# A change to a kernel

A Trainium2 kernel in Tile. Each change is traced through the code before it is run; then its result is given, and at the end why.

## The inputs

From the reference program:

~~~python
D_MODEL = 1024
BATCH = 1
SEQ = 4096
DEPTH = 1
N_MIXERS = 4
EPS = 1e-6
NEG = -1e30
BIG = 1e30
T5_BUCKETS = 32
T5_MAX_DIST = 128
ATTN_HEADS = 16
HEAD_DIM = D_MODEL // ATTN_HEADS
KV_HEADS = 4
GQA = ATTN_HEADS // KV_HEADS
Q_BLOCK = 128
SWA_WINDOW = 128
RWKV_HEAD = 64
RWKV_HEADS = D_MODEL // RWKV_HEAD
RWKV_LORA_W = 64
RWKV_LORA_A = 64
RWKV_GN_EPS = 64e-5
NSA_CMP_LEN = 32
NSA_CMP_STRIDE = 16
NSA_CMP_HIDDEN = 128
NSA_SEL_LEN = 64
NSA_TOPK = 16
NSA_WINDOW = 512
NSA_SEL_QCHUNK = 64
LRU_WIDTH = 1280
LRU_BLOCKS = 16
LRU_BLOCK = LRU_WIDTH // LRU_BLOCKS
LRU_C = 8.0
CONV_WIDTH = 4
kernel_name = "hybrid_swa_rwkv7_nsa_rglru_trunk"
~~~

The reference program's inputs, by name, type and shape:

~~~text
x: float32 [1, 4096, 1024]
t5_table: float32 [32, 16]
norm_g: float32 [1, 1024]
final_g: float32 [1024]
a_w_in: float32 [1, 1024, 2560]
a_sinks: float32 [1, 16]
a_w_out: float32 [1, 1024, 1024]
b_mu: float32 [0, 6, 1024]
b_w_in: float32 [0, 1024, 4096]
b_w0: float32 [0, 1024]
b_w1: float32 [0, 1024, 64]
b_w2: float32 [0, 64, 1024]
b_a0: float32 [0, 1024]
b_a1: float32 [0, 1024, 64]
b_a2: float32 [0, 64, 1024]
b_k_k: float32 [0, 1024]
b_k_a: float32 [0, 1024]
b_r_k: float32 [0, 16, 64]
b_lnx_w: float32 [0, 1024]
b_lnx_b: float32 [0, 1024]
b_w_out: float32 [0, 1024, 1024]
c_w_in: float32 [0, 1024, 3632]
c_cmp_pos_k: float32 [0, 32, 64]
c_cmp_k_w1: float32 [0, 2048, 128]
c_cmp_k_w2: float32 [0, 128, 64]
c_cmp_pos_v: float32 [0, 32, 64]
c_cmp_v_w1: float32 [0, 2048, 128]
c_cmp_v_w2: float32 [0, 128, 64]
c_w_out: float32 [0, 1024, 1024]
d_w_in: float32 [0, 1024, 2560]
d_conv_w: float32 [0, 4, 1280]
d_conv_b: float32 [0, 1280]
d_gate_a_w: float32 [0, 16, 80, 80]
d_gate_a_b: float32 [0, 1280]
d_gate_x_w: float32 [0, 16, 80, 80]
d_gate_x_b: float32 [0, 1280]
d_lambda: float32 [0, 1280]
d_w_out: float32 [0, 1280, 1024]
~~~

## The kernel

This version passes the check below.

~~~python
import math
from contextlib import ExitStack
import numpy as np
import concourse.bass as bass
import concourse.tile as tile
from concourse import mybir
from concourse._compat import with_exitstack
F32 = mybir.dt.float32
F16 = mybir.dt.float16
I32 = mybir.dt.int32
AF = mybir.ActivationFunctionType
OP = mybir.AluOpType
AX = mybir.AxisListType
T = 4096
D = 1024
H = 16
G = 4
HD = 64
P = 128
KC = D // P
TB = 256
NTB = T // TB
WIN = 128
BUCKETS = 32
MAX_DIST = 128
EPS = 1e-6
BIG = 1e34
SX = 2.0 ** 6
SW = 2.0 ** 6
SQ = 2.0 ** 4
SP = 2.0 ** 10
SY = 2.0 ** 2
SO = 2.0 ** 8
PROJ = SX * SW
SCORE = SQ * SQ * math.sqrt(HD)
YS = SY / (SQ * SP * 2.0 * PROJ)
def one_hot_buckets():
    exact = BUCKETS // 2
    hot = np.zeros((BUCKETS, 2 * WIN), np.float32)
    for y in range(2 * WIN):
        d = (WIN - 1 - y) % WIN
        b = d
        if d >= exact:
            b = exact + int(math.log(d / exact) / math.log(MAX_DIST / exact) * (BUCKETS - exact))
            b = min(b, BUCKETS - 1)
        hot[b, y] = 1.0
    return hot
@with_exitstack
def tile_swa_block(ctx, tc, x, xt, t5, norm_g, final_g, w_q, w_kv, w_z, sinks, w_out, hot, out):
    nc = tc.nc
    NQ, NKV = H * HD, G * HD
    const = ctx.enter_context(tc.tile_pool(name="const", bufs=1))
    work = ctx.enter_context(tc.tile_pool(name="work", bufs=1))
    start = ExitStack()
    ramp = start.enter_context(tc.tile_pool(name="ramp", bufs=1))
    pools = {}
    def open_attn():
        start.close()
        pools["attn"] = ctx.enter_context(tc.tile_pool(name="attn", bufs=1, reuse_waits="tile"))
    def atile(shape, dt, tag, bufs):
        return pools["attn"].tile(shape, dt, tag=tag, name=tag, bufs=bufs)
    psum = ctx.enter_context(tc.tile_pool(name="psum", bufs=1, space=bass.MemoryType.PSUM))
    dram = ctx.enter_context(tc.tile_pool(name="dram", bufs=1, space=bass.MemoryType.DRAM))
    def ps(tag, bufs=1, shape=(P, 512), dt=F32):
        return psum.tile(list(shape), dt, tag=tag, name=tag, bufs=bufs)
    gs = const.tile([P, KC], F32, name="gs")
    mhalf = const.tile([P, 1], F32, name="mhalf")
    nc.vector.memset(mhalf, -0.5)
    warm = const.tile([P, 1], F32, name="warm")
    nc.scalar.activation(warm, mhalf, AF.Square)
    xin, xf = {}, {}
    def load_xin(tb):
        xi = work.tile([P, 2, D], F32, tag="xin", name="xin", bufs=1)
        for t in range(2):
            xin[tb, t] = xi[:, t, :]
            r0 = tb * TB + t * P
            nc.sync.dma_start(xin[tb, t], x[r0:r0 + P, :])
    def load_xf(tb):
        for i in range(2):
            xf[tb, i] = work.tile([P, 4, TB], F32, tag="xf", name="xf", bufs=2)
            nc.sync.dma_start(xf[tb, i], xt[tb, :, 4 * i:4 * i + 4, :])
    def load_kv(kc):
        st = work.tile([P, 512], F32, tag=("q00", "q01", "q10", "q11", "z00", "z01", "z10", "z11")[kc], name="wst",
                       bufs=1)
        nc.sync.dma_start(st, w_kv[kc * P:(kc + 1) * P, :])
        return st
    load_xin(0)
    load_xf(0)
    nc.scalar.dma_start(gs, norm_g.rearrange("(c p) -> p c", p=P))
    kv = [load_kv(kc) for kc in range(KC)]
    th = const.tile([BUCKETS, H], F32, name="th")
    nc.scalar.dma_start(th, t5)
    hb = work.tile([BUCKETS, 2 * WIN], F32, tag="mc", name="hb", bufs=4)
    nc.scalar.dma_start(hb, hot)
    s1 = const.tile([P, H], F32, name="s1")
    nc.scalar.dma_start(s1, bass.AP(tensor=sinks.tensor, offset=sinks.offset, ap=[[0, P], [1, H]]))
    ORDER = (("11", "X"), ("s1", "Z"), ("s2", "X"), ("12", "W"), ("s3", "X"), ("s4", "Z"), ("22", "X"))
    LEFT = ("11", "s1", "s2", "12", "s3", "s4", "22")
    RIGHT = ("11", "t1", "t2", "21", "t3", "22", "t4")
    PLAIN = {"q": 2, "z": 3, "o": 3}
    POOLED = ("22",)
    BLOCKS = ("11", "12", "21", "22")
    STATIC = 90
    ZBLOCKS = (7, 9, 2, 3)
    OBLOCKS = (16, 16, 24, 33)
    PAIRS_BY = {0: (1, 4, 2, 3), 1: (2, 2, 2, 1), 2: (3, 1, 0, 2)}
    QSUMS_IN, FIFTH_IN, SPREAD_IN, XLOAD = 5, 12, 8, 6
    SUMS = {"q": (14, 19, 25, 38), "z": (41, 52, 53, 55), "o": (60, 69, 73, 76)}
    FIFTH = 5
    HOME = {"11": 0, "21": 1, "22": 2, "12": 3}
    wq = [const.tile([P, 4, 2, 512], F16, name=f"wq{n}") for n in range(4)]
    wkv = const.tile([P, KC, 2, 512], F16, name="wkv")
    wqs = {n: dram.tile([P, 4, 2, 512], F16, name=f"wqs{n}") for n in (1, 2, 4, 5, 6)}
    wzs = {n: dram.tile([P, 4, 2, 512], F16, name=f"wzs{n}") for n in set(LEFT) | set(BLOCKS)}
    wos = {n: dram.tile([P, 4, 2, 512], F16, name=f"wos{n}") for n in set(RIGHT) | set(BLOCKS)}
    stored = {}
    def store(where, w, c=None):
        stored[id(where)] = stored.get(id(where), 0) + (4 if c is None else 1)
        nc.scalar.dma_start(where if c is None else where[:, c], w)
    def split(hi, lo, f, scale):
        nc.scalar.activation(hi, f, AF.Copy, scale=scale)
        nc.vector.scalar_tensor_tensor(lo, f, scale, hi, op0=OP.mult, op1=OP.subtract)
    def split_pool(hi, lo, f, scale):
        nc.gpsimd.tensor_tensor(f, f, scale.to_broadcast([P, 512]), op=OP.mult)
        nc.gpsimd.tensor_copy(hi, f)
        nc.gpsimd.tensor_tensor(lo, f, hi, op=OP.subtract)
    def load_pair(w, c, st):
        for j in range(2):
            nc.sync.dma_start(st[:, j, :], w[(4 * j + c) * P:(4 * j + c + 1) * P, :])
        return st
    def factor(name, left, st):
        def blk(i, j):
            return st[:, j - 1, (i - 1) * 512:i * 512] if left else st[:, i - 1, (j - 1) * 512:j * 512]
        if name[0] not in "st":
            return blk(int(name[0]), int(name[1]))
        dst, l, r, op = {"s1": ((2, 1), (2, 1), (2, 2), OP.add), "s2": ((1, 1), (2, 1), (1, 1), OP.subtract),
                         "s3": ((2, 2), (2, 2), (1, 1), OP.subtract), "s4": ((1, 2), (1, 2), (1, 1), OP.subtract),
                         "t1": ((1, 2), (1, 2), (1, 1), OP.subtract), "t2": ((2, 2), (2, 2), (1, 2), OP.subtract),
                         "t3": ((1, 1), (2, 2), (1, 1), OP.subtract), "t4": ((2, 1), (2, 1), (2, 2), OP.subtract)}[name]
        nc.gpsimd.tensor_tensor(blk(*dst), blk(*l), blk(*r), op=op)
        return blk(*dst)
    def g_of(name, left, c):
        return gs[:, 4 * int(name[1]) - 4 + c:4 * int(name[1]) - 3 + c] if left else SO
    def to_dram(where, c, f, scale):
        w = work.tile([P, 2, 512], F16, tag="op", name="wsp", bufs=4)
        split(w[:, 0], w[:, 1], f, scale)
        store(where, w, c)
    def plain_q(name, c, st):
        w = wq[HOME[name]]
        split(w[:, c, 0], w[:, c, 1], factor(name, True, st), g_of(name, True, c))
    def plain_z(name, raw):
        w = work.tile([P, 4, 2, 512], F16, tag="ws", name="ws", bufs=4)
        for c in range(4):
            (split_pool if name in POOLED else split)(w[:, c, 0], w[:, c, 1], factor(name, True, raw[c]),
                                                      g_of(name, True, c))
        WS["z", name] = w
        store(wzs[name], w)
    def plain_o(c):
        st = load_pair(w_out, c, atile([P, 2, D], F32, "r", 1))
        for name in BLOCKS:
            to_dram(wos[name], c, factor(name, False, st), SO)
    def sums(s, w, c, left, to):
        keep = []
        def load():
            keep.append(load_pair(w, c, work.tile([P, 2, D], F32, tag="stage", name="wst", bufs=1)))
        def scale(j):
            nc.scalar.activation(keep[0][:, j, :], keep[0][:, j, :], AF.Copy, scale=gs[:, 4 * j + c:4 * j + c + 1])
        at("load", s, load)
        if left:
            for j in range(2):
                at("high", s + 3, scale, j)
        for i, (n, name) in enumerate((n, name) for n, name in enumerate(LEFT if left else RIGHT) if name[0] in "st"):
            at("sum", s + 4 + i // 2, lambda name=name: keep.append(factor(name, left, keep[0])))
            at_split(s + 5 + i // 2, lambda n=n, name=name, i=i: to(s + 5 + i // 2, n, name, c, keep[1 + i]))
    def sum_to(s, where, c, f, scale):
        w = work.tile([P, 2, 512], F16, tag="wsp", name="wsp", bufs=3)
        nc.scalar.activation(w[:, 0], f, AF.Copy, scale=scale)
        at("turn", s + 1, lambda: store(where, w, c))
        return lambda: nc.vector.scalar_tensor_tensor(w[:, 1], f, scale, w[:, 0], op0=OP.mult, op1=OP.subtract)
    def sum_q(s, n, name, c, f):
        return sum_to(s, wqs[n], c, f, 1.0)
    def sum_z(s, n, name, c, f):
        return sum_to(s, wzs[name], c, f, 1.0)
    def sum_o(s, n, name, c, f):
        return sum_to(s, wos[name], c, f, SO)
    ji = work.tile([P, 512], I32, tag="mc", name="ji", bufs=4)[:, :P]
    nc.gpsimd.iota(ji, pattern=[[1, P]], base=0, channel_multiplier=-1)
    ident = const.tile([P, P], F32, name="ident")
    nc.vector.tensor_scalar(ident, ji, 0.0, None, op0=OP.is_equal)
    own_m = const.tile([P, P], F16, name="own_m")
    nc.vector.tensor_scalar(own_m, ji, 0.0, None, op0=OP.is_ge)
    ij = work.tile([P, 512], I32, tag="mc", name="ij", bufs=4)[:, :HD]
    for a in range(2):
        nc.gpsimd.iota(ij[a * HD:(a + 1) * HD], pattern=[[-1, HD]], base=0, channel_multiplier=1)
    sel = const.tile([P, HD], I32, name="sel")
    nc.vector.tensor_scalar(sel, ij, 0.0, None, op0=OP.is_ge)
    pre = work.tile([P, 4, P], F32, tag="xt4", name="pre", bufs=1)
    nc.vector.memset(pre[:, 0, HD:], -BIG)
    nc.vector.memset(pre[:, 1, :HD], 0.0)
    for r in range(2):
        nc.vector.tensor_scalar(pre[:, r, r * HD:(r + 1) * HD], ij, 0.0, -BIG, op0=OP.is_lt, op1=OP.mult)
    nc.vector.tensor_scalar(gs, gs, SW, None, op0=OP.mult)
    xs = {}
    sq = {}
    def x_square(tb, t):
        sq[tb, t] = work.tile([P, 1], F32, tag="rs", name="rs", bufs=2)
        nc.scalar.activation(xin[tb, t], xin[tb, t], AF.Square, accum_out=sq[tb, t])
    def power(s, scale, eps, tag):
        ms = work.tile([P, 1], F32, tag=tag + "ms", name="ms", bufs=2)
        nc.vector.tensor_scalar(ms, s, scale, eps, op0=OP.mult, op1=OP.add)
        rr = work.tile([P, 1], F32, tag=tag + "rr", name="rr", bufs=2)
        nc.gpsimd.tensor_tensor(rr, ms, mhalf, op=OP.pow)
        return rr
    def x_factor(tb):
        for t in range(2):
            xs[tb, t] = power(sq.pop((tb, t)), 1.0 / (D * SX * SX), EPS / (SX * SX), "x")
    rows = {}
    def x_row(tb):
        p = ps("tp", 2)[:, 0:TB]
        for t in range(2):
            nc.tensor.transpose(p[:, t * P:(t + 1) * P], xs[tb, t].to_broadcast([P, P]), ident)
        rows[tb] = p
    def x_scale(tb, i):
        f = xf[tb, i]
        nc.vector.tensor_tensor(f, f, rows[tb][:, None, :].to_broadcast([P, 4, TB]), op=OP.mult)
    XB, XS = {}, {}
    def x_split(tb, i):
        d = work.tile([P, 4, 2, TB], F16, tag=f"xb{i}", name="xb", bufs=1)
        nc.scalar.activation(d[:, :, 0, :], xf[tb, i], AF.Copy)
        XB[tb, i] = d
        return lambda: nc.vector.tensor_tensor(d[:, :, 1, :], xf[tb, i], d[:, :, 0, :], op=OP.subtract)
    def x_blk(tb, i, j):
        return xf[tb, i - 1][:, :, (j - 1) * P:j * P]
    SUM = {"t1": ((1, 2), (1, 2), (1, 1)), "t2": ((1, 2), (2, 2), (1, 2)),
           "t3": ((1, 1), (1, 2), (1, 1)), "t4": ((2, 1), (2, 1), (1, 2))}
    def x_sum(tb, n):
        dst, l, r = (x_blk(tb, *b) for b in SUM[n])
        nc.gpsimd.tensor_tensor(dst, l, r, op=OP.subtract)
    def x_sum_split(tb, n):
        s = x_blk(tb, *SUM[n][0])
        d = work.tile([P, 4, 2, P], F16, tag=f"x{n}", name="xs", bufs=1)
        nc.scalar.activation(d[:, :, 0, :], s, AF.Copy)
        XS[tb, n] = d
        return lambda: nc.vector.tensor_tensor(d[:, :, 1, :], s, d[:, :, 0, :], op=OP.subtract)
    PASSES = ((0, 0), (0, 1), (1, 0))
    def right_x(tb, name, kc, xi):
        if name[0] == "t":
            return XS[tb, name][:, kc, xi, :]
        i, t = int(name[0]) - 1, int(name[1]) - 1
        return XB[tb, i][:, kc, xi, t * P:(t + 1) * P]
    WS = {}
    def load_s(key, name, src):
        assert stored[id(src)] == 4, name
        WS[key, name] = work.tile([P, 4, 2, 512], F16, tag="ws", name="ws", bufs=4)
        nc.sync.dma_start(WS[key, name], src)
    def stream(key, name):
        return lambda kc, wi: WS[key, name][:, kc, wi, :]
    def left_q(name):
        n = LEFT.index(name)
        return (lambda kc, wi: wq[n][:, kc, wi, :]) if n < len(wq) else stream("q", name)
    def load_fifth():
        w = work.tile([P, 4, 2, 512], F16, tag="stage", name="wq4", bufs=1)
        assert stored[id(wqs[4])] == 4
        nc.sync.dma_start(w, wqs[4])
        wq.append(w)
    def load_q(n):
        assert stored[id(wqs[n])] == 4, n
        nc.sync.dma_start(wq[n], wqs[n])
    def left_q_plain(name):
        return lambda kc, wi: wq[HOME[name]][:, kc, wi, :]
    def left_z(name):
        return stream("z", name)
    def product_t(tb, left, right, p, place, fresh):
        for c in range(4):
            k = 0
            for kc in range(4):
                for wi, xi in PASSES:
                    nc.tensor.matmul(place(p, c), left(kc, wi)[:, c * P:(c + 1) * P], right_x(tb, right, kc, xi),
                                     start=fresh and c == 0 and k == 0, stop=c == 3 and k == 11,
                                     skip_group_check=not fresh)
                    k += 1
    def place_q(p, c):
        return p.rearrange("p (b s c i) -> p b c s i", b=2, s=2, c=2)[:, c // 2, c % 2]
    def place_z(p, c):
        return p[:, c * P:(c + 1) * P]
    def xx(tb, xi, kc):
        return XB[tb, kc // 4][:, kc % 4, xi, :]
    def proj_k(tb, gp, p):
        k = 0
        for kc in range(KC):
            for wi, xi in PASSES:
                nc.tensor.matmul(p[:, gp * TB:(gp + 1) * TB], wkv[:, kc, wi, gp * P:(gp + 1) * P], xx(tb, xi, kc),
                                 start=k == 0, stop=k == 23)
                k += 1
    Q, V, Z = {}, {}, {}
    K = const.tile([P, 2, 2, 2, P + TB], F16, name="K")
    nc.vector.memset(K[:, :, :, :, TB:], 0.0)
    def copy_m(p, scale):
        m = work.tile([P, 512], F32, tag="mc", name="mc", bufs=4)
        nc.scalar.activation(m, p, AF.Copy, scale=scale)
        return m
    def add_m(p, m):
        c = work.tile([P, 512], F32, tag="cc", name="cc", bufs=2)
        nc.vector.tensor_tensor(c, p, m, op=OP.add)
        return c
    def add_mm(a, b):
        c = work.tile([P, 512], F32, tag="cc", name="cc", bufs=2)
        nc.gpsimd.tensor_tensor(c, a, b, op=OP.add)
        return c
    def done_q(tb, gp, t, f):
        q = work.tile([P, 2, 512], F16, tag=f"q{gp}{t}", name="q", bufs=1)
        half = [slice(e * HD, (e + 1) * HD) for e in range(2)]
        for e in range(2):
            nc.scalar.activation(q[half[e], e], f[half[e]], AF.Copy, scale=SQ / PROJ)
        Q[tb, gp, t] = q
        def low():
            for e in range(2):
                nc.vector.scalar_tensor_tensor(q[half[1 - e], e], f[half[e]], SQ / PROJ, q[half[e], e], op0=OP.mult,
                                               op1=OP.subtract)
        return low
    keys_of = []
    def shift_k(tb):
        keys_of.clear()
        nc.vector.tensor_copy(K[:, :, :, :, 0:P], K[:, :, :, :, TB:])
    def evac_k(tb, p):
        keys_of.append(tb)
        pv = p.rearrange("p (g t) -> p g t", g=2)
        half = [slice(e * HD, (e + 1) * HD) for e in range(2)]
        for e in range(2):
            nc.scalar.activation(K[half[e], e, 0, :, P:], pv[half[e]], AF.Copy, scale=SQ / PROJ)
        for e in range(2):
            nc.vector.scalar_tensor_tensor(K[half[e], e, 1, :, P:], pv[half[e]], SQ / PROJ, K[half[e], e, 0, :, P:],
                                           op0=OP.mult, op1=OP.subtract)
        for e in range(2):
            nc.scalar.activation(K[half[1 - e], e, 0, :, P:], K[half[e], e, 0, :, P:], AF.Copy)
        def low():
            for e in range(2):
                nc.vector.tensor_copy(K[half[1 - e], e, 1, :, P:], K[half[e], e, 1, :, P:])
        return low
    def first_kv():
        pk, pv = bank(("k", 0), "a"), bank(("v", 0), "b")
        n = 0
        for kc in range(KC):
            for wi, xi in PASSES:
                for a in range(2):
                    nc.tensor.matmul(pk[:, a * TB:(a + 1) * TB], wkv[:, kc, wi, a * P:(a + 1) * P], xx(0, xi, kc),
                                     start=n == 0, stop=n == 47)
                    nc.tensor.matmul(pv[:, a * TB:(a + 1) * TB], xx(0, xi, kc)[:, a * P:(a + 1) * P],
                                     wkv[:, kc, wi, NKV:], start=n == 0, stop=n == 47)
                    n += 1
    def proj_v(tb, t, p):
        k = 0
        for kc in range(KC):
            for wi, xi in PASSES:
                nc.tensor.matmul(p[:, t * TB:(t + 1) * TB], xx(tb, xi, kc)[:, t * P:(t + 1) * P],
                                 wkv[:, kc, wi, NKV:], start=k == 0, stop=k == 23)
                k += 1
    VF, DV = {}, {}
    DF = {}
    def evac_v(tb, p):
        v = work.tile([P, 2, 2, NKV], F16, tag="v", name="v", bufs=2)
        V[tb] = v
        pv = p.rearrange("p (t f) -> p t f", t=2)
        f = work.tile([P, 2, NKV], F32, tag="vf", name="vf", bufs=2)
        VF[tb] = f
        nc.scalar.activation(f, pv, AF.Copy, scale=SQ / PROJ)
        nc.scalar.activation(v[:, :, 0, :], pv, AF.Copy, scale=SQ / PROJ)
        return lambda: nc.vector.tensor_tensor(v[:, :, 1, :], f, v[:, :, 0, :], op=OP.subtract)
    def diff_v(tb):
        f = VF[tb]
        d = work.tile([P, 2, NKV], F32, tag="mc", name="df", bufs=4)
        if tb:
            nc.gpsimd.tensor_tensor(d[:, 0], f[:, 0], VF[tb - 1][:, 1], op=OP.subtract)
        else:
            nc.gpsimd.tensor_copy(d[:, 0], f[:, 0])
        nc.gpsimd.tensor_tensor(d[:, 1], f[:, 1], f[:, 0], op=OP.subtract)
        DF[tb] = d
    def split_dv(tb):
        d = DF.pop(tb)
        dv = work.tile([P, 2, 2, NKV], F16, tag="dv", name="dv", bufs=1)
        DV[tb] = dv
        nc.scalar.activation(dv[:, :, 0, :], d, AF.Copy)
        return lambda: nc.vector.tensor_tensor(dv[:, :, 1, :], d, dv[:, :, 0, :], op=OP.subtract)
    def done_z(tb, gp, t, f):
        z = work.tile([P, 512], F32, tag=f"z{gp}{t}", name="z", bufs=1)
        nc.scalar.activation(z, f, AF.Tanh, scale=0.5 / PROJ)
        Z[tb, gp, t] = z
        return lambda: nc.vector.scalar_tensor_tensor(z, z, 1.0, f, op0=OP.add, op1=OP.mult)
    bias = const.tile([P, H // 2, HD + P], F32, name="bias")
    sink = const.tile([P, G, 2, 2], F32, name="sink")
    gf = const.tile([P, D], F32, name="gf")
    def bias_rows():
        pe = ps("tp", 2)
        nc.tensor.matmul(pe[:H, :2 * WIN], th, hb, start=True, stop=True)
        return pe
    def make_bias(pe):
        row = work.tile([H, 2 * WIN], F32, tag="cc", name="row", bufs=2)
        nc.vector.tensor_scalar(row, pe[:H, :2 * WIN], SCORE, None, op0=OP.mult)
        COPIES = 16
        scr = dram.tile([H, COPIES, 2 * WIN], F32, name="scr")
        nc.sync.dma_start(scr, row[:, None, :].to_broadcast([H, COPIES, 2 * WIN]))
        def spread():
            for e in range(2):
                for i in range(0, HD, COPIES):
                    src = bass.AP(tensor=scr.tensor, offset=scr.offset + e * COPIES * 2 * WIN + HD - 1 - i,
                                  ap=[[2 * WIN - 1, COPIES], [2 * COPIES * 2 * WIN, H // 2], [1, HD + P]])
                    nc.sync.dma_start(bias[e * HD + i:e * HD + i + COPIES], src)
        s4 = s1.rearrange("p (g c e) -> p g c e", g=G, c=2)
        for e in range(2):
            for r in range(2):
                nc.vector.tensor_scalar(sink[e * HD:(e + 1) * HD, :, r, :], s4[e * HD:(e + 1) * HD, :, :, e], -1.0,
                                        None, op0=OP.mult)
        return spread
    class Pair:
        def __init__(self, tb, gp, t):
            self.tb, self.gp, self.t = tb, gp, t
            self.first = tb == 0 and t == 0
            self.s, self.pt, self.pm, self.c = {}, {}, {}, None
            self.steps = [0, 0]
        def step(self, e, n):
            assert self.steps[e] == n, (self.tb, self.gp, self.t, e, n)
            self.steps[e] = n + 1
        def scores(self, e):
            for r in range(2):
                self.half(e, r)
        def half(self, e, r):
            assert keys_of == [self.tb]
            q = Q[self.tb, self.gp, self.t]
            s = ps("s", 2, (P, 2, 256))
            for hp in range(2):
                lhs = q[:, e, (2 * hp + r) * P:(2 * hp + r + 1) * P]
                for hl in range(2):
                    k = K[:, e, hl, self.gp]
                    if r == 0:
                        rhs = k[:, self.t * P:self.t * P + 3 * HD]
                    else:
                        a = k[:, self.t * P + 3 * HD:self.t * P + 4 * HD]
                        rhs = bass.AP(tensor=a.tensor, offset=a.offset, ap=[a.ap[0], [-HD, 3], [1, HD]])
                    nc.tensor.matmul(s[:, hp, 0:3 * HD], lhs, rhs, start=hl == 0, stop=hl == 1)
            self.s[e, r] = s
        def post(self, e):
            self.step(e, 0)
            g = 2 * self.gp + e
            if not self.c:
                self.c = atile([P, 8, P + 1], F32, "c", 2)
                self.m = work.tile([P, 8], F32, tag="m", name="m", bufs=3)
                self.l = work.tile([P, 8], F32, tag="l", name="l", bufs=3)
                sk = sink[:, 2 * self.gp:2 * self.gp + 2].rearrange("p g r c -> p (g r c)")
                nc.gpsimd.tensor_copy(self.c[:, :, P], sk)
            for r in range(2):
                s = self.s.pop((e, r))
                dst, src = s[:, :, 0:HD], s[:, :, 2 * HD:3 * HD]
                if r:
                    dst, src = src, dst
                nc.vector.copy_predicated(dst, sel[:, None, :].to_broadcast([P, 2, HD]), src)
                for hp in range(2):
                    u = 4 * e + 2 * r + hp
                    b = bias[:, 2 * g + hp, (1 - r) * HD:(1 - r) * HD + P]
                    sv = s[:, hp, r * HD:r * HD + P]
                    cu = self.c[:, u, :P]
                    if self.first:
                        nc.vector.tensor_tensor(cu, sv, b, op=OP.add)
                        sv, b = cu, pre[:, r, :]
                    nc.vector.tensor_tensor_reduce(out=cu, in0=sv, in1=b, scale=-1.0 / SCORE,
                                                   scalar=sink[:, g, r, hp:hp + 1], op0=OP.add, op1=OP.min,
                                                   accum_out=self.m[:, u:u + 1])
        def exps(self, e):
            self.step(e, 1)
            for u in range(4 * e, 4 * e + 4):
                cu = self.c[:, u, :]
                nc.scalar.activation(cu, cu, AF.Exp, bias=self.m[:, u:u + 1], scale=-1.0,
                                     accum_out=self.l[:, u:u + 1])
        def normalise(self, e):
            self.step(e, 2)
            rl = work.tile([P, 4], F32, tag="rl", name="rl", bufs=3)
            nc.vector.reciprocal(rl, self.l[:, 4 * e:4 * e + 4])
            cu = self.c[:, 4 * e:4 * e + 4, :P]
            nc.vector.tensor_tensor(cu, cu, rl[:, :, None].to_broadcast([P, 4, P]), op=OP.mult)
        def turn(self, e):
            self.step(e, 3)
            p = ps("tp", 2)
            pv = p.rearrange("p (h q) -> p h q", h=4)
            for u in range(4):
                r, hp = divmod(u, 2)
                nc.tensor.transpose(pv[:, 2 * hp:2 * hp + 2, r * HD:(r + 1) * HD], self.c[:, 4 * e + u, :P], ident)
            w = atile([P, 2, 512], F16, f"pt{e}", 1)
            m = atile([P, 2, 512], F16, f"pm{e}", 1)
            self.pt[e], self.pm[e] = w, m
            nc.scalar.activation(w[:, 0], p, AF.Copy, scale=SP)
            def low():
                nc.vector.scalar_tensor_tensor(w[:, 1], p, SP, w[:, 0], op0=OP.mult, op1=OP.subtract)
                nc.vector.tensor_tensor(m.rearrange("p l (h q) -> p (l h) q", h=4),
                                        w.rearrange("p l (h q) -> p (l h) q", h=4),
                                        own_m[:, None, :].to_broadcast([P, 8, P]), op=OP.mult)
            return low
        def values(self):
            o = ps("o")
            tb, t = self.tb, self.t
            if self.first:
                todo = [(self.pm, V[tb], 0)]
            else:
                todo = [(self.pt, V[tb] if t else V[tb - 1], 1 - t), (self.pm, DV[tb], t)]
            n = 3 * len(todo)
            k = 0
            for w, v, vt in todo:
                for vi, pi in PASSES:
                    for e in range(2):
                        g = 2 * self.gp + e
                        nc.tensor.matmul(o[e * HD:(e + 1) * HD, :], v[:, vt, vi, g * HD:(g + 1) * HD], w[e][:, pi],
                                         start=k == 0, stop=k == n - 1)
                    k += 1
            self.o = o
        def gate(self):
            y = atile([P, 512], F32, f"y{self.gp}{self.t}", 1)
            nc.vector.scalar_tensor_tensor(y, self.o, YS, Z[self.tb, self.gp, self.t], op0=OP.mult, op1=OP.mult)
            Y[self.tb, self.t, self.gp] = y
    Y = {}
    R = {}
    def load_r(tb):
        r = (atile([P, 2, D], F32, "r", 1) if tb < NTB - 1 else
             work.tile([P, 2, D], F32, tag="xin", name="xin", bufs=1))
        for t in range(2):
            R[tb, t] = r[:, t, :]
            r0 = tb * TB + t * P
            nc.sync.dma_start(R[tb, t], x[r0:r0 + P, :])
    YO = {}
    YSUM = {"s1": ((1, 0), (1, 0), (1, 1), OP.add), "s2": ((1, 0), (1, 0), (0, 0), OP.subtract),
            "s4": ((0, 1), (0, 1), (1, 0), OP.subtract), "s3": ((1, 0), (1, 1), (1, 0), OP.subtract)}
    def sum_y(tb, name):
        dst, l, r, op = YSUM[name]
        nc.gpsimd.tensor_tensor(Y[(tb, *dst)], Y[(tb, *l)], Y[(tb, *r)], op=op)
    def split_y(tb, name):
        s = Y[(tb, *YSUM[name][0])] if name in YSUM else Y[tb, int(name[0]) - 1, int(name[1]) - 1]
        YO[tb, name] = work.tile([P, 2, 512], F16, tag="op", name="yo", bufs=4)
        yo = YO[tb, name]
        nc.scalar.activation(yo[:, 0], s, AF.Copy)
        return lambda: nc.vector.tensor_tensor(yo[:, 1], s, yo[:, 0], op=OP.subtract)
    def product_o(tb, left, right, p, fresh):
        k = 0
        for c in range(4):
            for wi, yi in PASSES:
                nc.tensor.matmul(p, YO[tb, left][:, yi, c * P:(c + 1) * P], right(c, wi), start=fresh and k == 0,
                                 stop=k == 11, skip_group_check=not fresh)
                k += 1
    def res(tb, t, eh):
        return R[tb, t][:, eh * 512:(eh + 1) * 512]
    CS = 1.0 / (SY * SO)
    def add_p(tb, t, eh, p):
        r = res(tb, t, eh)
        nc.vector.scalar_tensor_tensor(r, p, CS, r, op0=OP.mult, op1=OP.add)
    def add_c(tb, t, eh, m):
        r = res(tb, t, eh)
        nc.gpsimd.tensor_tensor(r, r, m, op=OP.add)
    def out_square(tb, t):
        junk = work.tile([P, D], F16, tag="op", name="junk", bufs=4)
        sq["o", tb, t] = work.tile([P, 1], F32, tag="ss", name="ss", bufs=2)
        nc.scalar.activation(junk, R[tb, t], AF.Square, accum_out=sq["o", tb, t])
    def out_factor(tb, t):
        R[tb, t, "rr"] = power(sq.pop(("o", tb, t)), 1.0 / D, EPS, "o")
    def out_store(tb, t):
        r = R[tb, t]
        nc.vector.scalar_tensor_tensor(r, r, R[tb, t, "rr"], gf, op0=OP.mult, op1=OP.mult)
        r0 = tb * TB + t * P
        nc.sync.dma_start(out[r0:r0 + P, :], r)
    def end_half(tb, t, eh):
        r = res(tb, t, eh)
        junk = work.tile([P, 512], F16, tag="op", name="junk", bufs=4)
        s = work.tile([P, 1], F32, tag="rs", name="es", bufs=2)
        nc.scalar.activation(junk, r, AF.Square, accum_out=s)
        if eh == 0:
            ms = work.tile([P, 1], F32, tag="oms", name="ms", bufs=2)
            nc.vector.tensor_scalar(ms, s, 1.0 / D, EPS, op0=OP.mult, op1=OP.add)
            R["ms", t] = ms
        else:
            ms = work.tile([P, 1], F32, tag="xms", name="ms", bufs=2)
            nc.vector.scalar_tensor_tensor(ms, s, 1.0 / D, R["ms", t], op0=OP.mult, op1=OP.add)
            rr = work.tile([P, 1], F32, tag="orr", name="rr", bufs=2)
            nc.gpsimd.tensor_tensor(rr, ms, mhalf, op=OP.pow)
            R["rr", t] = rr
        nc.vector.tensor_tensor(r, r, gf[:, eh * 512:(eh + 1) * 512], op=OP.mult)
    def end_store(tb, t):
        rr = R["rr", t]
        r0 = tb * TB + t * P
        a, b = res(tb, t, 0), res(tb, t, 1)
        nc.vector.tensor_scalar(a, a, rr, None, op0=OP.mult)
        nc.scalar.activation(b, b, AF.Copy, scale=rr)
        nc.sync.dma_start(out[r0:r0 + P, 0:512], a)
        nc.sync.dma_start(out[r0:r0 + P, 512:], b)
    SLOTS = 25
    total = SLOTS * (NTB + 1) + 30
    PHASES = ("bank", "attn", "sum", "norm", "turn", "high", "move", "low", "soft", "load", "main", "scores")
    work_of = [{n: [] for n in PHASES} for _ in range(total)]
    def at(phase, s, f, *a):
        work_of[s][phase].append(lambda: f(*a))
    def at_two(first, second, s, f, *a):
        rest = []
        at(first, s, lambda: rest.append(f(*a)))
        at(second, s, lambda: rest[0]())
    def at_split(s, f, *a):
        at_two("high", "low", s, f, *a)
    banks = {}
    def bank(key, name):
        banks[key] = ps(f"p{name}")
        return banks[key]
    def filler(slots, key, name, f, evac):
        at("main", slots[0], lambda: f(0, bank(key, name)))
        at("main", slots[1], lambda: f(1, banks[key]))
        at_two("bank", "low", slots[1] + 1, lambda: evac(banks[key]))
    def chain(slots, key, names, f, steps, last_low):
        def go(n):
            b = "XZW".index(ORDER[n][1])
            p = bank((key, b), names[b]) if n in (0, 1, 3) else banks[key, b]
            f(n, p)
        for n, s in enumerate(slots):
            at("main", s, go, n)
            def empty(n=n):
                return steps[n](banks[key, "XZW".index(ORDER[n][1])])
            if n == 6 and last_low:
                at_two("bank", "low", s + 1, empty)
            else:
                at("bank", s + 1, empty)
    def chain_t(S, tb, key, names, left, place, done):
        keep = {}
        k = key
        def copy(name):
            return lambda p: keep.update({name: copy_m(p, 1.0)})
        def add(name, m):
            return lambda p: keep.update({name: add_m(p, keep[m])})
        steps = [copy("m1"), copy("m5"), copy("u2"), add("11", "m1"), copy("u3"), add("12", "u2"),
                 lambda p: done(tb, 1, 0, p)]
        chain(S[k], (key, tb), names,
              lambda n, p: product_t(tb, left(LEFT[n]), RIGHT[n], p, place, n in (0, 1, 3)), steps, True)
        at("sum", S[k + "p22"], lambda: keep.update({"22": add_mm(keep["u3"], keep["m5"])}))
        for gp, t in ((0, 0), (0, 1), (1, 1)):
            at_split(S[f"{k}s{gp + 1}{t + 1}"], lambda gp=gp, t=t: done(tb, gp, t, keep[f"{gp + 1}{t + 1}"]))
    def plain(slots, key, names, f, done):
        for b, (i, j) in enumerate(((1, 1), (1, 2), (2, 1), (2, 2))):
            def go(k, b=b, i=i, j=j):
                if k == 1:
                    bank((key, b), names[b])
                f(i, j, k, banks[key, b], k == 1)
            for k in (1, 2):
                at("main", slots[2 * b + k - 1], go, k)
            def empty(b=b, i=i, j=j):
                return done(i - 1, j - 1, banks[key, b]) or (lambda: None)
            at_two("bank", "low", slots[2 * b + 1] + 1, empty)
    def plain_t(slots, tb, key, names, left, place, done):
        plain(slots, (key, tb), names,
              lambda i, j, k, p, fresh: product_t(tb, left(f"{i}{k}"), f"{k}{j}", p, place, fresh),
              lambda gp, t, p: done(tb, gp, t, p))
    STEADY = {
        "q": (0, 1, 3, 5, 6, 4, 9), "k": (7, 8), "v": (10, 12), "z": (11, 13, 14, 15, 17, 16, 20),
        "o": (43, 44, 46, 48, 49, 47, 52),
        "qplain": (0, 1, 2, 3, 4, 5, 6, 6), "zplain": (11, 13, 14, 15, 16, 17, 20, 20),
        "oplain": (43, 44, 46, 47, 48, 49, 50, 50),
        "qp22": 9, "qs11": 7, "qs12": 6, "qs22": 15, "vd": 14, "dv": 18,
        "zp22": 20, "zs11": 18, "zs12": 29, "zs22": 26,
        "op": (50, 48, 49, 55), "on": (52, 56), "om": (54, 58), "os": (58, 61), "res": 40,
        "ysum": {"s1": 41, "s2": 43, "s4": 44, "s3": 46},
        "ysplit": {"11": 40, "s1": 42, "12": 41, "s2": 44, "s4": 45, "s3": 47, "22": 49},
        "yplain": {"11": 40, "12": 41, "21": 44, "22": 45},
        "pairs": {(0, 0): (10, 11, 14, 20, 22, 12, 13, 17, 18, 20, 25, 27),
                  (1, 0): (16, 17, 21, 22, 27, 18, 21, 23, 24, 26, 29, 31),
                  (0, 1): (22, 23, 25, 26, 33, 24, 25, 28, 29, 32, 36, 38),
                  (1, 1): (26, 28, 30, 35, 37, 29, 30, 33, 35, 37, 39, 40)},
        "xload": 5, "xq": (11, 11), "xm": 12, "xr": 13, "xscale": (14, 14), "xsplit": (16, 19),
        "xsum": {"t1": 17, "t2": 22, "t3": 26, "t4": 27},
        "xsumsplit": {"t1": 19, "t2": 24, "t3": 29, "t4": 28},
    }
    SHORT = (1, 2, 2, 4, 6, 2, 3, 3, 5, 7, 8, 9)
    def moved(pairs, by):
        return {p: tuple(s + d for s in v) for (p, v), d in zip(pairs.items(), by)}
    FIRST = dict(STEADY, k=(0, 1), v=(2, 3), qplain=(4, 5, 6, 7, 8, 9, 10, 10), vd=5, dv=6,
                 zplain=(11, 12, 13, 14, 15, 16, 17, 17), xload=XLOAD)
    LAST_PAIRS = (11, 14, 17, 20)
    LAST_V, LAST_DV, LAST_Z12, LAST_ZP, LAST_Z22 = 17, 18, 19, 21, 23
    LAST_O = (24, 30, 26, 30, 34, 35, 31, 35)
    LAST_Y = (21, 24, 27, 29)
    LAST = dict(STEADY, vd=LAST_V, dv=LAST_DV, zs12=LAST_Z12, zp22=LAST_ZP, zs22=LAST_Z22,
                pairs={p: tuple(s + d for d in SHORT) for p, s in zip(STEADY["pairs"], LAST_PAIRS)},
                oplain=LAST_O, yplain=dict(zip(BLOCKS, LAST_Y)), res=25)
    PLAIN_X = dict(xsplit=(21, 22), xsum={"t1": 22, "t2": 24, "t3": 26, "t4": 27},
                   xsumsplit={"t1": 23, "t2": 25, "t3": 29, "t4": 28})
    NEXT_TO_LAST = dict(STEADY, op=(49, 48, 47, 51), on=(50, 54), om=(51, 55), os=(52, 56))
    def block(tb):
        s0 = SLOTS * tb
        plan = {0: FIRST, NTB - 2: NEXT_TO_LAST, NTB - 1: LAST}.get(tb, STEADY)
        def there(v):
            if isinstance(v, dict):
                return {k: there(a) for k, a in v.items()}
            return tuple(s0 + s for s in v) if isinstance(v, tuple) else s0 + v
        isplain = {n: tb < m for n, m in PLAIN.items()}
        last = tb == NTB - 1
        isplain["o"] |= last
        if tb in PAIRS_BY:
            plan = dict(plan, pairs=moved(plan["pairs"], PAIRS_BY[tb]))
        if isplain["z"]:
            plan = dict(plan, **PLAIN_X)
        S = {k: there(v) for k, v in plan.items()}
        if isplain["q"]:
            plain_t(S["qplain"], tb, "q", "cabc" if tb == 0 else "abca", left_q_plain, place_q, done_q)
        else:
            for n in range(4 if tb < FIFTH else 5, 7):
                at("load", S["q"][n] - 4, load_s, "q", LEFT[n], wqs[n])
            chain_t(S, tb, "q", "abc", left_q, place_q, done_q)
        if tb:
            at("attn", S["k"][1], shift_k, tb)
            filler(S["k"], ("k", tb), "b", lambda a, p: proj_k(tb, a, p), lambda p: evac_k(tb, p))
            filler(S["v"], ("v", tb), "c", lambda a, p: proj_v(tb, a, p), lambda p: evac_v(tb, p))
        at("sum", S["vd"], diff_v, tb)
        at_split(S["dv"], split_dv, tb)
        if isplain["z"]:
            slots = S["zplain"]
            for b, s in zip(BLOCKS, (slots[0] - 4, slots[0] - 3, slots[4] - 4, slots[5] - 4)):
                if tb:
                    at("load", s, load_s, "z", b, wzs[b])
            plain_t(slots, tb, "z", "abca" if tb == 0 else "baba", left_z, place_z, done_z)
        else:
            for n, s in enumerate(S["z"]):
                at("load", s - 4, load_s, "z", LEFT[n], wzs[LEFT[n]])
            chain_t(S, tb, "z", "bac", left_z, place_z, done_z)
        for (gp, t), (sc0, po0, ex0, no0, tu0, sc1, po1, ex1, no1, tu1, va, ga) in S["pairs"].items():
            pr = Pair(tb, gp, t)
            for e, (sc, po, ex, no, tu) in enumerate(((sc0, po0, ex0, no0, tu0), (sc1, po1, ex1, no1, tu1))):
                at("scores", sc, pr.scores, e)
                at("attn", po, pr.post, e)
                at("soft", ex, pr.exps, e)
                at("norm", no, pr.normalise, e)
                at_two("turn", "low", tu, pr.turn, e)
            at("attn", va, pr.values)
            at("attn", ga, pr.gate)
        if isplain["o"]:
            slots = S["oplain"]
            for s, n, b in sorted((s, n, ("11", "21", "12", "22")[n % 4]) for n, s in enumerate(slots)):
                at("load", s - 4, load_s, ("o", n), b, wos[b])
            for b, s in S["yplain"].items():
                at_split(s, split_y, tb, b)
            plain(slots, ("o", tb), "bacb" if last else "cbac" if tb + 1 < PLAIN["z"] else "cabc",
                  lambda i, j, k, p, fresh: product_o(tb, f"{i}{k}", stream(("o", 4 * i + 2 * j + k - 7), f"{k}{j}"), p,
                                                      fresh),
                  lambda t, eh, p: (add_p(tb, t, eh, p), end_half(tb, t, eh) if last else None)[1])
        else:
            for n, s in enumerate(S["o"]):
                at("load", s - 4, load_s, "o", RIGHT[n], wos[RIGHT[n]])
            for n, s in S["ysum"].items():
                at("sum", s, sum_y, tb, n)
            for n, s in S["ysplit"].items():
                at_split(s, split_y, tb, n)
            keep = {}
            def copy(name):
                return lambda p: keep.update({name: copy_m(p, CS)})
            steps = [copy(0), copy(1), copy(2), lambda p: add_p(tb, 0, 0, p), copy(3), lambda p: add_p(tb, 0, 1, p),
                     lambda p: add_p(tb, 1, 0, p)]
            chain(S["o"], ("o", tb), "cab", lambda n, p: product_o(tb, LEFT[n], stream("o", RIGHT[n]), p, n in (0, 1, 3)),
                  steps, False)
            for i, (t, eh) in enumerate(((0, 0), (1, 1), (0, 1), (1, 1))):
                at("sum", S["op"][i], lambda i=i, t=t, eh=eh: add_c(tb, t, eh, keep[i]))
        at("load", S["res"], load_r, tb)
        for t in range(2):
            if last:
                at("soft", S["oplain"][4 * t + 3] + 1, end_store, tb, t)
                continue
            at("soft", S["on"][t], out_square, tb, t)
            at("attn", S["om"][t], out_factor, tb, t)
            at("move", S["os"][t], out_store, tb, t)
        if tb + 1 < NTB:
            at("load", S["xload"], load_xin, tb + 1)
            at("load", S["xload"], load_xf, tb + 1)
            for t in range(2):
                at("soft", S["xq"][t], x_square, tb + 1, t)
            at("attn", S["xm"], x_factor, tb + 1)
            at("attn", S["xr"], x_row, tb + 1)
            for i in range(2):
                at("move", S["xscale"][i], x_scale, tb + 1, i)
                at_split(S["xsplit"][i], x_split, tb + 1, i)
            if tb + 1 >= min(PLAIN["q"], PLAIN["z"]):
                for n in SUM:
                    at("sum", S["xsum"][n], x_sum, tb + 1, n)
                    at_split(S["xsumsplit"][n], x_sum_split, tb + 1, n)
    for tb in range(NTB):
        block(tb)
    raw = {}
    def split_kv(kc):
        split(wkv[:, kc, 0], wkv[:, kc, 1], kv[kc], gs[:, kc:kc + 1])
    def opening():
        shift_k(0)
        for t in range(2):
            x_square(0, t)
        x_factor(0)
        split_kv(0)
        x_row(0)
        for i in range(2):
            x_scale(0, i)
        low = x_split(0, 0)
        split_kv(1)
        low()
        low = x_split(0, 1)
        split_kv(2)
        low()
        rows = bias_rows()
        for kc in range(3, KC):
            split_kv(kc)
        first_kv()
        spread = make_bias(rows)
        for c in range(4):
            st = (work.tile([P, 2, D], F32, tag="ws", name="wst", bufs=4) if c < 3 else
                  ramp.tile([P, 2, D], F32, tag="raw3", name="wst", bufs=1))
            raw["q", c] = load_pair(w_q, c, st)
        spread()
        for c in range(3):
            raw["z", c] = load_pair(w_z, c, ramp.tile([P, 2, D], F32, tag=f"raw{c}", name="wst", bufs=1))
        for name in BLOCKS[:2]:
            for c in range(4):
                plain_q(name, c, raw["q", c])
        low_k, low_v = evac_k(0, banks["k", 0]), evac_v(0, banks["v", 0])
        low_k()
        low_v()
        for name in BLOCKS[2:]:
            for c in range(4):
                plain_q(name, c, raw["q", c])
    ENGINES = {mybir.EngineType.PE, mybir.EngineType.Activation, mybir.EngineType.DVE, mybir.EngineType.Pool}
    with tc.manual_schedule(engines=ENGINES):
        opening()
    raw["z", 3] = load_pair(w_z, 3, ramp.tile([P, 2, D], F32, tag="raw3", name="wst", bufs=1))
    for n, name in enumerate(BLOCKS):
        at("move", ZBLOCKS[n], lambda name=name: plain_z(name, [raw["z", c] for c in range(4)]))
    work_of[12]["bank"].insert(0, open_attn)
    at("load", 12, lambda: nc.sync.dma_start(gf, bass.AP(tensor=final_g.tensor, offset=final_g.offset,
                                                         ap=[[0, P], [1, D]])))
    stored[id(wqs[6])] = 4
    at("load", 12, lambda: nc.sync.dma_start(wqs[6], wq[HOME["22"]]))
    for c in range(4):
        at("move", OBLOCKS[c], plain_o, c)
        sums(SUMS["q"][c], w_q, c, True, sum_q)
        sums(SUMS["z"][c], w_z, c, True, sum_z)
        sums(SUMS["o"][c], w_out, c, False, sum_o)
    for n in (1, 2):
        at("load", SLOTS * PLAIN["q"] - QSUMS_IN + n, load_q, n)
    at("load", SLOTS * FIFTH - FIFTH_IN, load_fifth)
    def emit(slots):
        for s in slots:
            for n in PHASES:
                for f in work_of[s][n]:
                    f()
    with tc.manual_schedule(engines={mybir.EngineType.PE}):
        emit(range(20))
    emit(range(20, STATIC))
    with tc.manual_schedule(engines=ENGINES):
        emit(range(STATIC, total))
def kernel(**inputs):
    import concourse.bacc as bacc
    from concourse.bass_utils import run_bass_kernel_spmd
    nc = bacc.Bacc("TRN2", target_bir_lowering=False, num_devices=1, dynamic_dma_scratch_size=1024)
    arrays, args = {}, []
    def give(name, a):
        a = np.ascontiguousarray(a)
        arrays[name] = a
        args.append(nc.dram_tensor(name, a.shape, mybir.dt.from_np(a.dtype), kind="ExternalInput").ap())
    def rows(a):
        return np.asarray(a, np.float32)
    x = rows(inputs["x"]).reshape(T, D)
    w = rows(inputs["a_w_in"]).reshape(D, -1)
    nq, nkv = H * HD, G * HD
    def heads(a):
        return a.reshape(D, 2, 2, H // G, HD).transpose(0, 1, 3, 2, 4).reshape(D, nq)
    give("in_x", x)
    give("in_xt", x.reshape(NTB, TB, KC, P).transpose(0, 3, 2, 1))
    for n in ("t5_table", "norm_g", "final_g"):
        give(f"in_{n}", rows(inputs[n]).reshape(-1) if n != "t5_table" else rows(inputs[n]))
    give("in_wq", heads(w[:, :nq]))
    give("in_wkv", w[:, nq:nq + 2 * nkv])
    give("in_wz", heads(w[:, nq + 2 * nkv:]))
    give("in_a_sinks", rows(inputs["a_sinks"]).reshape(H))
    give("in_wo", rows(inputs["a_w_out"]).reshape(2, 2, H // G, HD, D).transpose(0, 2, 1, 3, 4).reshape(nq, D))
    give("in_hot", one_hot_buckets())
    args.append(nc.dram_tensor("out_0", (T, D), F32, kind="ExternalOutput").ap())
    with tile.TileContext(nc, schedule_with_timeline_sim=True) as tc:
        tile_swa_block(tc, *args)
    r = run_bass_kernel_spmd(nc, [arrays], core_ids=[0])
    return np.asarray(r.results[0]["out_0"]).reshape(1, T, D)
~~~

## The check

Each version is built for the chip and then run in the instruction-level simulator with its race detector on. The run must end, and the outputs must be finite and agree with the reference within bounds. A version can fail by a data race, a semaphore race, a deadlock, NaN or inf, wrong values, a read of memory that it has not written, or a refusal by the build. The simulator fills memory that was never written with NaN and refuses most reads of bytes that still belong to an earlier tile. Tile gives a tile its slot at its first write; tiles of one tag take their slots in the order in which the code first writes them, while other ready work may be reordered; a deadlock over slots is found when the kernel is built.

## Change 1, to the kernel above

~~~diff
--- before.py
+++ after.py
@@ -63,6 +63,11 @@
     dram = ctx.enter_context(tc.tile_pool(name="dram", bufs=1, space=bass.MemoryType.DRAM))
     def ps(tag, bufs=1, shape=(P, 512), dt=F32):
         return psum.tile(list(shape), dt, tag=tag, name=tag, bufs=bufs)
+    MERGED = 4
+    turns = []
+    def turn_bank(tb):
+        turns.append(0)
+        return ps("tp" if MERGED <= tb < NTB - 1 or len(turns) % 2 else "tq")
     gs = const.tile([P, KC], F32, name="gs")
     mhalf = const.tile([P, 1], F32, name="mhalf")
     nc.vector.memset(mhalf, -0.5)
@@ -216,7 +221,7 @@
             xs[tb, t] = power(sq.pop((tb, t)), 1.0 / (D * SX * SX), EPS / (SX * SX), "x")
     rows = {}
     def x_row(tb):
-        p = ps("tp", 2)[:, 0:TB]
+        p = turn_bank(tb)[:, 0:TB]
         for t in range(2):
             nc.tensor.transpose(p[:, t * P:(t + 1) * P], xs[tb, t].to_broadcast([P, P]), ident)
         rows[tb] = p
@@ -390,7 +395,7 @@
     sink = const.tile([P, G, 2, 2], F32, name="sink")
     gf = const.tile([P, D], F32, name="gf")
     def bias_rows():
-        pe = ps("tp", 2)
+        pe = turn_bank(0)
         nc.tensor.matmul(pe[:H, :2 * WIN], th, hb, start=True, stop=True)
         return pe
     def make_bias(pe):
@@ -415,6 +420,7 @@
         def __init__(self, tb, gp, t):
             self.tb, self.gp, self.t = tb, gp, t
             self.first = tb == 0 and t == 0
+            self.second = MERGED <= tb < NTB - 1 and gp == 1
             self.s, self.pt, self.pm, self.c = {}, {}, {}, None
             self.steps = [0, 0]
         def step(self, e, n):
@@ -478,13 +484,17 @@
             nc.vector.tensor_tensor(cu, cu, rl[:, :, None].to_broadcast([P, 4, P]), op=OP.mult)
         def turn(self, e):
             self.step(e, 3)
-            p = ps("tp", 2)
+            p = turn_bank(self.tb)
             pv = p.rearrange("p (h q) -> p h q", h=4)
             for u in range(4):
                 r, hp = divmod(u, 2)
                 nc.tensor.transpose(pv[:, 2 * hp:2 * hp + 2, r * HD:(r + 1) * HD], self.c[:, 4 * e + u, :P], ident)
-            w = atile([P, 2, 512], F16, f"pt{e}", 1)
-            m = atile([P, 2, 512], F16, f"pm{e}", 1)
+            if self.second:
+                w = work.tile([P, 2, 512], F16, tag="wsp", name="pt", bufs=3)
+                m = work.tile([P, 2, 512], F16, tag="op" if self.pm else "wsp", name="pm", bufs=4 if self.pm else 3)
+            else:
+                w = atile([P, 2, 512], F16, f"pt{e}", 1)
+                m = atile([P, 2, 512], F16, f"pm{e}", 1)
             self.pt[e], self.pm[e] = w, m
             nc.scalar.activation(w[:, 0], p, AF.Copy, scale=SP)
             def low():
@@ -494,7 +504,7 @@
                                         own_m[:, None, :].to_broadcast([P, 8, P]), op=OP.mult)
             return low
         def values(self):
-            o = ps("o")
+            o = ps("tq" if self.second else "o")
             tb, t = self.tb, self.t
             if self.first:
                 todo = [(self.pm, V[tb], 0)]
@@ -667,6 +677,7 @@
         "xsum": {"t1": 17, "t2": 22, "t3": 26, "t4": 27},
         "xsumsplit": {"t1": 19, "t2": 24, "t3": 29, "t4": 28},
     }
+    VA0, GA0, VA1, GA1, TN, TN1, T0, T1, XR, G1 = 29, 30, 39, 40, 35, 34, 38, 36, 14, 0
     SHORT = (1, 2, 2, 4, 6, 2, 3, 3, 5, 7, 8, 9)
     def moved(pairs, by):
         return {p: tuple(s + d for s in v) for (p, v), d in zip(pairs.items(), by)}
@@ -681,6 +692,12 @@
                 oplain=LAST_O, yplain=dict(zip(BLOCKS, LAST_Y)), res=25)
     PLAIN_X = dict(xsplit=(21, 22), xsum={"t1": 22, "t2": 24, "t3": 26, "t4": 27},
                    xsumsplit={"t1": 23, "t2": 25, "t3": 29, "t4": 28})
+    BY_TWO = {
+        "pairs": {(0, 0): (10, 11, 14, 20, 22, 12, 13, 17, 18, 20, VA0, GA0),
+                  (1, 0): (16, 17, 21, 22, 27, 18, 21, 23, 24, 25, VA0, GA0 + G1),
+                  (0, 1): (22, 23, 25, 26, 33, 24, 25, 28, 29, 31, VA1, GA1),
+                  (1, 1): (26, 28, 30, TN, T0, 29, 30, 33, TN1, T1, VA1, GA1 + G1)},
+        "xr": XR, "xscale": (XR + 1, XR + 1)}
     NEXT_TO_LAST = dict(STEADY, op=(49, 48, 47, 51), on=(50, 54), om=(51, 55), os=(52, 56))
     def block(tb):
         s0 = SLOTS * tb
@@ -692,6 +709,8 @@
         isplain = {n: tb < m for n, m in PLAIN.items()}
         last = tb == NTB - 1
         isplain["o"] |= last
+        if MERGED <= tb < NTB - 1:
+            plan = dict(plan, **BY_TWO)
         if tb in PAIRS_BY:
             plan = dict(plan, pairs=moved(plan["pairs"], PAIRS_BY[tb]))
         if isplain["z"]:
~~~

### Trace

1. Hunks in order.
 - `turn_bank(tb)`: counter `turns`; PSUM tag "tp" with bufs=2 becomes "tp" and "tq" with bufs=1 each.
 - `x_row` and `bias_rows` take their bank from it.
 - `Pair.second`: gp 1 of blocks 4..14.
 - `turn`: second pairs put pt/pm in work tags "wsp" (3) and "op" (4) instead of pt0/pt1/pm0/pm1.
 - `values`: second pairs accumulate in "tq", others in "o".
 - Constants and `BY_TWO`: new turn, values and gate slots, x_row at 14, x_scale at 15.
 - `block`: applies `BY_TWO` for 4 <= tb < 15.

2. Does PSUM still fit? Before: tp 2, pa, pb, pc, s 2, o = 8 banks. After: tp 1, tq 1, the same six others = 8, which is exactly the eight banks the Trainium skill gives. SBUF: no new tag; wsp and op tiles are [P,2,512] F16, equal in size to their existing users, with the same bufs. Nothing is refused here.

3. Which bank does each early call take? `turns.append(0)` runs before the parity test, so call 1, x_row(0), takes tp; call 2, `bias_rows`, takes tq; call 3, x_row(1), takes tp. Unmerged calls alternate, so two consecutive ones never share a bank. That matches two buffers, except for x_row(4), which is forced to tp.

4. Can forced x_row(4) lock up? Block 3 issues it at slot 75+13=88, and x_scale follows at 89 in "move". Block 2's (1,1) is shifted by 2, so both its turns are at 50+39=89, phase "turn", before "move". One of them takes tp and waits for x_scale(4). x_scale reads only xf and the finished row; neither needs that turn. Slot 89 lies in `emit(range(20, STATIC))`, where order is free beyond tag order. If the other turn's ACT copy runs, its low on DVE follows. No cycle.

5. Block 3 to block 4. Block 3 turns: 95,95; 101,102; 107,108; 112,112, alternating banks. x_row(5) is at 100+14=114 on tp, after the low of 112. Block 3's values remain on "o" (gate (1,1) at 115). Block 4's first "tq" use is values at 129, long after the last tq turn at 112.

6. Middle block, tp with one buffer. Turns at relative 20, 22, 25, 27, 31, 33, 36, 38; each is emptied by ACT in "turn" and DVE in "low" of the same slot. The previous block's last turn is 38-25=13, x_row is 14 ("attn"), x_scale 15 ("move"), next turn 20. No two tp lives overlap. x_factor at 12 supplies `xs`; x_split at 16 follows x_scale at 15.

7. tq and o in a middle block. Values of (0,0) and (1,0) are both at 29, gates at 30; values of (0,1) and (1,1) at 39, gates at 40. gp 0 uses o, gp 1 uses tq, so each bank is freed by its gate ten or more slots before the next write. Accumulation: e=0 and e=1 write partitions 0..63 and 64..127, each with its own `start=k == 0`. By the Trainium skill's PSUM page that clears bits only in the quadrants written, so neither half disturbs the other, and the transposes' old bits in tq are cleared.

8. Is pt/pm readable at the moved values? (0,0): turns 22 and 20, values 29. (1,0): turns e1 at 25, e0 at 27, values 29. (0,1): 31, 33, then 39. (1,1): e1 at 36, e0 at 38, then 39. All lows precede. Slots: pt0/pt1/pm0/pm1 now serve only gp 0; (0,0) frees them at 29 and (0,1) claims them at 31; next block claims at 45, after 39.

9. wsp: the first turn of a second pair sees `self.pm` empty and takes two wsp tiles; the second takes one wsp and one op. That is exactly three wsp, freed at 29, claimed again from 36, freed at 39, next claim 50. Could `sum_to` still hold wsp? Its last start is 76+6=82, stored at 83; the first new claim is 100+25=125.

10. op has four slots. pm is first written in "low" of 27. Live there: block tb-1's yo "22" (split 24, read in main 27), pm, and junk in "soft" 27: three. The earlier yo tiles were read by 24. The other pm appears at 38 and is freed at 39, before yo "11" at 40. Block 14's out_square is at 50 and 54, outside both lives.

11. Order of steps in `Pair`. (1,1): e0 post 28, exps 30, normalise 35, turn 38; e1 post 30, exps 33, normalise 34, turn 36. (1,0) e1: 21, 23, 24, 25. (0,1) e1: 25, 28, 29, 31. The `step` assertions hold. The c tiles, two of them: (0,1) claims at 23 after (0,0) frees at 22; (1,1) at 28 after 27; next block's at 36 and 42 after 33 and 38.

12. Other lives stretched by the later values and gates. V[tb+1] is written at relative 38 and replaces V[tb-1], last read at 29. DV[tb+1] comes at 43, after 39. z00 is rewritten at 43, after gate 30; z01 is ready at 29, before gate 40. Y: gate (0,0) at 30 overwrites what block tb-1 read by 19; y10 was last split at 22; y01 and y11 by 24, rewritten at 40. Readers: split "11" at 40 is in "high", after the gates; sum s1 at 41.

13. The end. Is x_row(15) given tq while block 13's (1,1) values hold it (both slot 364, gate 365)? Calls before it: bias 1, x_rows 0..14 = 15, turns 14*8 = 112, total 128. It is call 129, odd, so tp, last emptied at 363. Block 14's last tq use ends at gate 390; block 15's turns begin at 392 and alternate. Its gp 1 pairs have `second` false and use pt0.. from 392, after block 14's values at 389.

14. New operands: the values matmuls read F16 SBUF; gate reads a single PSUM input through DVE, as it did with o. Both are legal placements. No arithmetic changes, so the numbers should not move.

15. Weighing: no cycle, stale read or overlap was found. The riskiest new access is values of gp 1 into "tq" beside alternating turns; it is closed by `"tp" if MERGED <= tb < NTB - 1`, with parity giving call 129 tp. Next is wsp filled to all three slots, closed by values at 29 before the turn at 36. The forecast is a pass.

Verdict before the run: it passes the check (chance of passing: 88 in 100).

### Result

The version passed the check. It also gave the right result on a Trainium2 chip.

## Why change 1 passed

A near version deadlocked:

~~~text
DeadlockException: Deadlock detected!
Tile xf_9291 (needed by I-9292, InstDMACopy from kernel.py::86) is waiting for a slot of tag 'xf' (without tag= or offset=, a tile's tag is its name) of pool 'work' (bufs=2); all of that tag's slots are held by xf_7869, xf_7871.
Tile xin_10710 (needed by I-10711, InstDMACopy from kernel.py::82) is waiting for a slot of tag 'xin' (without tag= or offset=, a tile's tag is its name) of pool 'work' (bufs=1); all of that tag's slots are held by xin_9288.
Tile pm_8270 (needed by I-8273, InstTensorTensor from kernel.py::502) is waiting for a slot of tag 'xt4' of pool 'work' (bufs=1); all of that tag's slots are held by xs_7693.
[cut]
~~~

From that version to this one:

~~~diff
--- before.py
+++ after.py
@@ -68,5 +68,5 @@
     def turn_bank(tb):
         turns.append(0)
-        return ps("tp" if tb >= MERGED or len(turns) % 2 else "tq")
+        return ps("tp" if MERGED <= tb < NTB - 1 or len(turns) % 2 else "tq")
     gs = const.tile([P, KC], F32, name="gs")
     mhalf = const.tile([P, 1], F32, name="mhalf")
@@ -421,5 +421,5 @@
             self.tb, self.gp, self.t = tb, gp, t
             self.first = tb == 0 and t == 0
-            self.second = tb >= MERGED and gp == 1
+            self.second = MERGED <= tb < NTB - 1 and gp == 1
             self.s, self.pt, self.pm, self.c = {}, {}, {}, None
             self.steps = [0, 0]
@@ -492,5 +492,5 @@
             if self.second:
                 w = work.tile([P, 2, 512], F16, tag="wsp", name="pt", bufs=3)
-                m = work.tile([P, 2, 512], F16, tag="xt4" if self.pm else "wsp", name="pm", bufs=1 if self.pm else 3)
+                m = work.tile([P, 2, 512], F16, tag="op" if self.pm else "wsp", name="pm", bufs=4 if self.pm else 3)
             else:
                 w = atile([P, 2, 512], F16, f"pt{e}", 1)
@@ -678,5 +678,5 @@
         "xsumsplit": {"t1": 19, "t2": 24, "t3": 29, "t4": 28},
     }
-    VA0, GA0, VA1, GA1, TN, TN1, T0, T1, XR, G1 = 29, 30, 39, 40, 35, 35, 37, 36, 13, 0
+    VA0, GA0, VA1, GA1, TN, TN1, T0, T1, XR, G1 = 29, 30, 39, 40, 35, 34, 38, 36, 14, 0
     SHORT = (1, 2, 2, 4, 6, 2, 3, 3, 5, 7, 8, 9)
     def moved(pairs, by):
~~~

The easiest place to break was the slot for a second pair's later `pm`. Four tiles, two `pt` and two `pm`, must live until `values`; "wsp" has three slots, so one goes elsewhere. This version writes `tag="op" if self.pm else "wsp"` with four slots.

For pair (1,1), that `pm` is written in "low" of 38 and read at 39, before the same block's first `yo` at 40. For (1,0) it is written at 27 beside `yo` "22" and the junk of "soft" 27: three of four slots.

The near version used "xt4", one slot. That is also the tag of `x_sum_split` for "t4" (`tag=f"x{n}"`), written at 28 for the next block and last read by its z product at 20, which is relative slot 45. Its (1,1) turn at 37 asked for the slot in between. DVE stops at `pm`, `values` at 39 needs `pm`, and the PE product at 45 that would free the slot stands behind `values` in the fixed engine order. The message says this: `pm_8270` waits for "xt4", held by `xs_7693`; that it is pair (1,1) is likely, since at 27 the earlier holder was read at 20. The xf and xin waits likely follow from it. The rule, that a slot is freed only after its tile's last access, here a read, is shown by the message and the code.

The trace in hindsight. Steps 9 and 10 decided it: they count "wsp" at exactly three and "op" at three of four, with the second `pm` gone at 39 before the `yo` at 40.

Step 5 is false in "95,95": block 3's first pair turns at 20 and 22, so 95 and 97. Step 7 is false in "ten or more slots before the next write": the gates at 30 are followed by values at 39, nine slots later; only the gap from 40 to 54 is longer. Step 12 is false in "y10 was last split at 22": that tile is `Y[tb, 0, 1]`, whose last split is "s4" at 45, relative slot 20; the split at 22 is "s3", which reads y01. In step 13 the turn at 392 is pair (0,0)'s; the gp 1 pairs of block 15 first turn at 395. None of these changes a conclusion.

The pass settles, for this build and run, that the shared slots form no cycle; the correct chip result is a separate observation. The near version's deadlock was found while building, so nothing of it reached a chip.

To carry over. When a tile is moved into another user's tag, list that tag's holders over the whole life of the new tile, including those written for the next block, and check that the tag has a free slot for it, or one whose holder does not have its last access waiting for, or queued in the fixed engine order behind, the new tile's first write or anything that waits for that write.
